# Modulate stage: number of late token tiles, and the order of the last tile transposes against the adaptive-parameter transposes

A Trainium2 kernel in raw Bass, reviewed for correctness before it was run.

## The reference

~~~python
import math
import jax
import jax.numpy as jnp
from jax import lax
import numpy as np
D_MODEL = 1024
BATCH = 1
SEQ = 1024
DEPTH = 1
GRID_W = 64
CTX_LEN = 256
RET_HEADS = 4
RET_DV = D_MODEL // (2 * RET_HEADS)
RET_DK = RET_DV // 2
HG_HEADS = 4
HG_DV = D_MODEL // (2 * HG_HEADS)
HG_DK = HG_DV
RET_QK_W = RET_HEADS * RET_DK
RET_V_W = RET_HEADS * RET_DV
HG_K_W = HG_HEADS * HG_DK
HG_V_W = HG_HEADS * HG_DV
PROJ_WIDTHS = (RET_QK_W, RET_QK_W, RET_V_W, RET_V_W, HG_K_W, HG_K_W, HG_K_W, HG_V_W, HG_V_W)
PROJ_W = sum(PROJ_WIDTHS)
CHUNK = 64
ROPE_BASE = 10000.0
EPS = 1e-6
N_EXPERTS = 32
TOP_K = 4
D_FF = D_MODEL
SWIGLU_LIMIT = 7.0
SWIGLU_ALPHA = 1.702
MOE_BLOCK = 128
kernel_name = "hybrid_retention_hgrn2_moe_dit"
def _rms(x):
    xf = x.astype(jnp.float32)
    return xf * lax.rsqrt(jnp.mean(xf * xf, axis=-1, keepdims=True) + EPS)
def rms_norm(x, w):
    return _rms(x) * w.astype(jnp.float32)
def to_heads(t, n_heads):
    b, n, _ = t.shape
    return t.reshape(b, n, n_heads, -1).transpose(0, 2, 1, 3)
def from_heads(t):
    b, h, n, d = t.shape
    return t.transpose(0, 2, 1, 3).reshape(b, n, h * d)
def axial_rope_tables(row, col):
    n_freq = RET_DK // 4
    inv = ROPE_BASE ** (-jnp.arange(n_freq, dtype=jnp.float32) / n_freq)
    ang = jnp.concatenate([row[:, None] * inv, col[:, None] * inv], axis=-1)
    return jnp.cos(ang), jnp.sin(ang)
def apply_rope(t, cos, sin):
    half = t.shape[-1] // 2
    t1, t2 = t[..., :half], t[..., half:]
    return jnp.concatenate([t1 * cos - t2 * sin, t1 * sin + t2 * cos], axis=-1)
def chunk_recurrence(q, k, v, log_a, s0):
    B, H, N, dk = q.shape
    dv = v.shape[-1]
    nc = N // CHUNK
    def to_chunks(t):
        return t.astype(jnp.float32).reshape(B, H, nc, CHUNK, t.shape[-1]).transpose(2, 0, 1, 3, 4)
    causal = jnp.tril(jnp.ones((CHUNK, CHUNK), dtype=bool))[:, :, None]
    def step(state, blk):
        qc, kc, vc, la = blk
        b = jnp.cumsum(la, axis=2)
        rel = b[:, :, :, None, :] - b[:, :, None, :, :]
        decay = jnp.exp(jnp.where(causal, rel, -jnp.inf))
        if la.shape[-1] == 1:
            scores = jnp.einsum('bhtd,bhsd->bhts', qc, kc) * decay[..., 0]
        else:
            scores = jnp.einsum('bhtsd,bhsd->bhts', qc[:, :, :, None, :] * decay, kc)
        out = (jnp.einsum('bhts,bhsv->bhtv', scores, vc)
               + jnp.einsum('bhtd,bhdv->bhtv', qc * jnp.exp(b), state))
        b_end = b[:, :, -1:, :]
        new_state = (jnp.exp(b_end[:, :, 0, :])[..., None] * state
                     + jnp.einsum('bhsd,bhsv->bhdv', kc * jnp.exp(b_end - b), vc))
        return new_state, out
    state, out = lax.scan(step, s0, (to_chunks(q), to_chunks(k), to_chunks(v), to_chunks(log_a)))
    return out.transpose(1, 2, 0, 3, 4).reshape(B, H, N, dv), state
def _flip(t):
    return jnp.flip(t, axis=2)
def bidirectional_scan(c_fwd, c_bwd, x_fwd, x_bwd):
    B, H, _, dk = c_fwd[0].shape
    dv = c_fwd[2].shape[-1]
    s0 = jnp.zeros((B, H, dk, dv), jnp.float32)
    oc_f, sc_f = chunk_recurrence(*c_fwd, s0)
    oc_b, sc_b = chunk_recurrence(*tuple(_flip(t) for t in c_bwd), s0)
    ox_f, _ = chunk_recurrence(*x_fwd, sc_f)
    ox_b, _ = chunk_recurrence(*tuple(_flip(t) for t in x_bwd), sc_b)
    return ox_f + _flip(ox_b), oc_f + _flip(oc_b)
def hybrid_mixer(u_x, u_c, w_in_l, w_out_l, lb_l, hg_norm_w_l, cos, sin, ctx_out):
    B, N, _ = u_x.shape
    C = u_c.shape[1]
    split_pts = [int(p) for p in np.cumsum(PROJ_WIDTHS)[:-1]]
    px = jnp.split(u_x @ w_in_l, split_pts, axis=-1)
    pc = jnp.split(u_c @ w_in_l, split_pts, axis=-1)
    hidx = jnp.arange(RET_HEADS, dtype=jnp.float32)
    lg_f = jnp.log1p(-(2.0 ** (-5.0 - 2.0 * hidx)))
    lg_b = jnp.log1p(-(2.0 ** (-6.0 - 2.0 * hidx)))
    def ret_qkv(p, rope):
        q = to_heads(p[0], RET_HEADS)
        k = to_heads(p[1], RET_HEADS) * (RET_DK ** -0.5)
        if rope:
            q = apply_rope(q, cos, sin)
            k = apply_rope(k, cos, sin)
        return q, k, to_heads(p[2], RET_HEADS)
    def dec(lg, n):
        return jnp.broadcast_to(lg[None, :, None, None], (B, RET_HEADS, n, 1))
    rqx, rkx, rvx = ret_qkv(px, True)
    rqc, rkc, rvc = ret_qkv(pc, False)
    ret_x, ret_c = bidirectional_scan((rqc, rkc, rvc, dec(lg_f, C)), (rqc, rkc, rvc, dec(lg_b, C)),
                                      (rqx, rkx, rvx, dec(lg_f, N)), (rqx, rkx, rvx, dec(lg_b, N)))
    def hg_dir(p, z, lb):
        q = jax.nn.silu(to_heads(p[4], HG_HEADS))
        lbh = lb.reshape(1, HG_HEADS, 1, HG_DK)
        f = lbh + (1.0 - lbh) * jax.nn.sigmoid(to_heads(z, HG_HEADS).astype(jnp.float32))
        return q, 1.0 - f, to_heads(p[7], HG_HEADS), jnp.log(f)
    hg_x, hg_c = bidirectional_scan(hg_dir(pc, pc[5], lb_l[0]), hg_dir(pc, pc[6], lb_l[1]),
                                    hg_dir(px, px[5], lb_l[0]), hg_dir(px, px[6], lb_l[1]))
    def merge(o_ret, o_hg, p):
        a = from_heads(_rms(o_ret)) * jax.nn.silu(p[3])
        b = from_heads(rms_norm(o_hg, hg_norm_w_l)) * jax.nn.silu(p[8])
        return jnp.concatenate([a, b], axis=-1) @ w_out_l
    y_x = merge(ret_x, hg_x, px)
    if ctx_out:
        return y_x, merge(ret_c, hg_c, pc)
    return y_x, None
def moe_ffn(h, router_w, router_b, w1, b1, w2, b2):
    T, D = h.shape
    logits = (h @ router_w + router_b).astype(jnp.float32)
    top_logit, top_idx = lax.top_k(logits, TOP_K)
    gates = jax.nn.softmax(top_logit, axis=-1)
    A = T * TOP_K
    flat_e = top_idx.reshape(A)
    flat_tok = jnp.arange(A, dtype=jnp.int32) // TOP_K
    order = jnp.argsort(flat_e)
    se, stok, sg = flat_e[order], flat_tok[order], gates.reshape(A)[order]
    counts = jnp.bincount(flat_e, length=N_EXPERTS)
    padded = (counts + MOE_BLOCK - 1) // MOE_BLOCK * MOE_BLOCK
    start = jnp.cumsum(counts) - counts
    pend = jnp.cumsum(padded)
    pstart = pend - padded
    dest = pstart[se] + jnp.arange(A, dtype=jnp.int32) - start[se]
    n_blocks = -(-A // MOE_BLOCK) + N_EXPERTS
    R = n_blocks * MOE_BLOCK
    row_tok = jnp.full((R,), T, jnp.int32).at[dest].set(stok)
    row_gate = jnp.zeros((R,), jnp.float32).at[dest].set(sg)
    block_e = jnp.minimum(jnp.searchsorted(pend, jnp.arange(n_blocks, dtype=jnp.int32) * MOE_BLOCK,
                                           side='right'), N_EXPERTS - 1)
    h_pad = jnp.concatenate([h, jnp.zeros((1, D), h.dtype)], axis=0)
    xb = h_pad[row_tok].reshape(n_blocks, MOE_BLOCK, D)
    def run_block(args):
        xblk, e = args
        hu = xblk @ w1[e] + b1[e]
        x_glu = jnp.minimum(hu[:, :D_FF], SWIGLU_LIMIT)
        x_lin = jnp.clip(hu[:, D_FF:], -SWIGLU_LIMIT, SWIGLU_LIMIT)
        act = x_glu * jax.nn.sigmoid(SWIGLU_ALPHA * x_glu) * (x_lin + 1.0)
        return act @ w2[e] + b2[e]
    yb = lax.map(run_block, (xb, block_e))
    y = jnp.zeros((T + 1, D), jnp.float32).at[row_tok].add(yb.reshape(R, D) * row_gate[:, None])
    return y[:T]
def setup_inputs(seed: int = 0) -> dict:
    key = jax.random.key(seed)
    ks = jax.random.split(key, 20)
    f32 = jnp.float32
    sd = D_MODEL ** -0.5
    nrm = lambda k, s: jax.random.normal(k, s, f32)
    return {
        "x": nrm(ks[0], (BATCH, SEQ, D_MODEL)),
        "c": nrm(ks[1], (BATCH, D_MODEL)),
        "ctx": nrm(ks[2], (BATCH, CTX_LEN, D_MODEL)),
        "c_ctx": nrm(ks[3], (D_MODEL,)),
        "w_ada": nrm(ks[4], (DEPTH, D_MODEL, 6 * D_MODEL)) * sd,
        "b_ada": nrm(ks[5], (DEPTH, 6 * D_MODEL)) * 0.02,
        "norm_mix_w": 1.0 + 0.02 * nrm(ks[6], (DEPTH, D_MODEL)),
        "norm_ffn_w": 1.0 + 0.02 * nrm(ks[7], (DEPTH, D_MODEL)),
        "w_in": nrm(ks[8], (DEPTH, D_MODEL, PROJ_W)) * sd,
        "w_out": nrm(ks[9], (DEPTH, D_MODEL, D_MODEL)) * sd,
        "hg_lb": nrm(ks[10], (DEPTH + 1, 2, HG_K_W)) * 0.5,
        "hg_norm_w": 1.0 + 0.02 * nrm(ks[11], (DEPTH, HG_DV)),
        "router_w": nrm(ks[12], (DEPTH, D_MODEL, N_EXPERTS)) * sd,
        "router_b": nrm(ks[13], (DEPTH, N_EXPERTS)) * 0.01,
        "w1": nrm(ks[14], (DEPTH, N_EXPERTS, D_MODEL, 2 * D_FF)) * sd,
        "b1": nrm(ks[15], (DEPTH, N_EXPERTS, 2 * D_FF)) * 0.02,
        "w2": nrm(ks[16], (DEPTH, N_EXPERTS, D_FF, D_MODEL)) * (D_FF ** -0.5),
        "b2": nrm(ks[17], (DEPTH, N_EXPERTS, D_MODEL)) * 0.02,
        "norm_final_w": 1.0 + 0.02 * nrm(ks[18], (D_MODEL,)),
    }
def reference(x, c, ctx, c_ctx, w_ada, b_ada, norm_mix_w, norm_ffn_w, w_in, w_out, hg_lb,
              hg_norm_w, router_w, router_b, w1, b1, w2, b2, norm_final_w):
    B, N, D = x.shape
    C = ctx.shape[1]
    ROWS = N // GRID_W
    row = jnp.repeat(jnp.arange(ROWS, dtype=jnp.float32), GRID_W)
    col = jnp.tile(jnp.arange(GRID_W, dtype=jnp.float32), ROWS)
    cos, sin = axial_rope_tables(row, col)
    lb_all = jnp.cumsum(jax.nn.softmax(hg_lb.astype(jnp.float32), axis=0), axis=0)
    s_c = jax.nn.silu(c.astype(jnp.float32))
    s_cc = jax.nn.silu(c_ctx.astype(jnp.float32))
    h_lat, h_ctx = x, ctx
    for l in range(DEPTH):
        last = l == DEPTH - 1
        sh1, sc1, g1, sh2, sc2, g2 = jnp.split(s_c @ w_ada[l] + b_ada[l], 6, axis=-1)
        csh1, csc1, cg1, csh2, csc2, cg2 = jnp.split(s_cc @ w_ada[l] + b_ada[l], 6, axis=-1)
        u_x = rms_norm(h_lat, norm_mix_w[l]) * (1.0 + sc1[:, None]) + sh1[:, None]
        u_c = rms_norm(h_ctx, norm_mix_w[l]) * (1.0 + csc1) + csh1
        y_x, y_c = hybrid_mixer(u_x, u_c, w_in[l], w_out[l], lb_all[l], hg_norm_w[l], cos, sin,
                                not last)
        h_lat = h_lat + g1[:, None] * y_x
        v_x = (rms_norm(h_lat, norm_ffn_w[l]) * (1.0 + sc2[:, None]) + sh2[:, None]).reshape(B * N, D)
        if last:
            y = moe_ffn(v_x, router_w[l], router_b[l], w1[l], b1[l], w2[l], b2[l])
        else:
            h_ctx = h_ctx + cg1 * y_c
            v_c = (rms_norm(h_ctx, norm_ffn_w[l]) * (1.0 + csc2) + csh2).reshape(B * C, D)
            y_all = moe_ffn(jnp.concatenate([v_c, v_x], axis=0), router_w[l], router_b[l],
                            w1[l], b1[l], w2[l], b2[l])
            h_ctx = h_ctx + cg2 * y_all[:B * C].reshape(B, C, D)
            y = y_all[B * C:]
        h_lat = h_lat + g2[:, None] * y.reshape(B, N, D)
    return rms_norm(h_lat, norm_final_w)
_drawn_inputs = setup_inputs
def setup_inputs(seed=0):
    import zlib
    import numpy as np
    out = dict(_drawn_inputs(seed))
    spreads = {}
    factors = {'hg_lb': 2.714,
     'hg_norm_w': 2.982,
     'router_b': 2.855,
     'b1': 6.587,
     'b2': 8.0,
     'norm_final_w': 2.874}
    for name, (base, spread) in spreads.items():
        noise = np.random.default_rng([zlib.crc32(name.encode()), seed]).standard_normal(out[name].shape)
        drawn = base * np.exp(spread * noise) if base else spread * noise
        out[name] = jnp.asarray(drawn.astype(out[name].dtype))
    for name, factor in factors.items():
        out[name] = (out[name] * factor).astype(out[name].dtype)
    return out
~~~

## The kernel before

This version passed the check below.

Parts that the change does not touch are left out, as marked.

~~~python
from contextlib import ExitStack
from itertools import accumulate
import numpy as np
import concourse.bass as bass
from concourse import mybir
F32 = mybir.dt.float32
F32R = mybir.dt.float32r
U32 = mybir.dt.uint32
I32 = mybir.dt.int32
ALU = mybir.AluOpType
ACT = mybir.ActivationFunctionType
AX = mybir.AxisListType
P = 128
D = 1024
KT = D // P
CTX, SEQ = 256, 1024
CT, LT = CTX // P, SEQ // P
NT = CT + LT
N = CTX + SEQ
HEADS = 4
RDK = 64
HALF = RDK // 2
ADA = 6 * D
NE = 32
TOPK = 4
EPS = 1e-6
CAP = 256
LIMIT = 7.0
PARTS = SEQ // CAP
UNITS = NE + TOPK * SEQ // CAP
SLOTS = 4
WSLOT = 2048
PIECES, RING = 12, 4
SBUF_TOP = 229344
LEVELS = [64, 32, 16, 8, 4, 2, 1]
FINE = LEVELS[2:]
EARLY = 6
O_RQ, O_RK, O_RV, O_RG, O_HQ, O_ZF, O_ZB, O_HV, O_HG = 0, 256, 512, 1024, 1536, 2048, 2560, 3072, 3584
def constants():
    p = np.arange(P)
    f = np.float32
    out = {"ident": np.eye(P, dtype=f)}
    t = np.arange(SEQ)
    inv = 10000.0 ** (-np.arange(RDK // 4) / (RDK // 4))
    ang = np.concatenate([(t // 64)[:, None] * inv, (t % 64)[:, None] * inv], 1)
    out["cos"] = np.cos(ang).astype(f).reshape(LT, P, HALF).transpose(1, 0, 2).reshape(P, LT * HALF)
    out["sin"] = np.sin(ang).astype(f).reshape(LT, P, HALF).transpose(1, 0, 2).reshape(P, LT * HALF)
    h = np.arange(HEADS)
    gf = 1.0 - 2.0 ** (-5.0 - 2.0 * h)
    gb = 1.0 - 2.0 ** (-6.0 - 2.0 * h)
    s, q = p[:, None], p[None, :]
    dec = [RDK ** -0.5 * (np.where(q >= s, gf[i] ** np.maximum(q - s, 0), 0) + np.where(q <= s, gb[i] ** np.maximum(s - q, 0), 0)) for i in h]
    out["retdecay"] = np.stack(dec, 1).astype(f)
    col = np.stack([np.stack([gf[i] ** (p + 1), gb[i] ** (P - p), RDK ** -0.5 * gf[i] ** (P - 1 - p), RDK ** -0.5 * gb[i] ** p,
                              np.where(p < RDK, gf[i] ** P, gb[i] ** P)], 1) for i in h])
    out["retcols"] = col.transpose(1, 0, 2).astype(f)
    row = np.stack([np.stack([gf[i] ** (p + 1), gb[i] ** (P - p)]) for i in h], 1).astype(f)
    out["retrows"] = np.broadcast_to(row.reshape(1, -1), (RDK, row.size)).copy()
    out["far_mask"] = ((s == q) | (s // 32 != q // 32)).astype(f)
    r, c = p[:, None] % 32, np.arange(32)[None, :]
    out["near_masks"] = np.stack([(r // (2 * hl) == c // (2 * hl)) & (r // hl != c // hl) for hl in FINE], 1).astype(f).reshape(P, -1)
    out["scanmask"] = np.tile((np.arange(SEQ // 2) % P != 0).astype(f)[None], (P, 1))
    out["earlier"] = (s < q).astype(f)
    out["tokens"] = (np.arange(LT)[None] * P + p[:, None]).astype(f)
    out["experts"] = np.tile(np.arange(NE, dtype=f)[None], (P, 1))
    place = np.arange(NE * SEQ)
    out["empty_lists"] = np.stack([SEQ + place % CAP, 0 * place], 1).astype(f)
    out["spare_rows"] = np.zeros((CAP, D), f)
    e, part = np.arange(NE)[:, None], CAP * np.arange(PARTS)[None]
    out["unit_ids"] = np.concatenate([0 * e + np.arange(UNITS)[None], e, 0 * e + part, e * SEQ + part], 1).astype(f)
    return out
def alone(engine, passed):
    engine.sem_inc(passed, 1)
class Steps:
    def __init__(self, engine, sem, base=0):
        self.engine, self.sem, self.base, self.n = engine, sem, base, 0
    def did(self, ins):
        self.n += 1
        ins.then_inc(self.sem, 1)
        return self.n
    def wait(self, n=None):
        self.engine.wait_ge(self.sem, self.base + (self.n if n is None else n))
    def link(self, ins):
        self.did(ins)
        self.wait()
class Machine:
    def __init__(self, nc, ctx):
        self.nc, self.ctx, self.sem_ctx, self.sems = nc, ctx, ctx, []
    def sb(self, name, shape, dt=F32):
        return self.ctx.enter_context(self.nc.sbuf_tensor(name, shape, dt))
    def sb_twice(self, name, shape):
        at = -(-self.nc.sbuf_base // 32) * 32
        x = self.sb(name, shape)
        return x, self.nc.alloc_sbuf_tensor_at(name + "_r", shape, F32R, offset=at)
    def ps(self, name, shape=(P, 512), dt=F32):
        return self.ctx.enter_context(self.nc.psum_tensor(name, list(shape), dt))
    def sem(self, name):
        self.sems.append(self.sem_ctx.enter_context(self.nc.semaphore(name)))
        return self.sems[-1]
    def stage(self, keep):
        self.sem_ctx, self.sems, self.stale = ExitStack(), [], keep["stale"].sems
        old = keep["stale"]
        keep["stale"] = self
        self.ctx.callback(old.sem_ctx.close)
        return self
    def clear_stale(self, g):
        for x in self.stale:
            g.sem_clear(x)
def modulate(nc, m, dram, keep):
    with ExitStack() as ctx:
        t = Machine(nc, ctx).stage(keep)
        TURNS, LATE = 3, 2
        xt = t.sb("xt", [P, NT, D])
        wa = [t.sb(f"wa{k}", [P, WSLOT]) for k in range(KT)]
        rows = t.sb("rows", [48, P])
        cols = t.sb("cols", [P, 48])
        scs = t.sb("scs", [P, 2, KT])
        square = t.sb("square", [P, D])
        ms = t.sb("ms", [P, NT])
        rstd = t.sb("rstd", [P, NT])
        eps = t.sb("eps", [P, 1])
        acol, bcol = keep["acol"], keep["bcol"]
        lbd = t.sb("lbd", [P, 8])
        adar = t.sb("adar", [2, 4, 512])
        part = t.sb("part", [P, 2, 512])
        of_row = t.sb("of_row", [P, 2, 2])
        tp = [t.ps(f"tp{i}") for i in range(TURNS)]
        pa = t.ps("pa")
        pr = [t.ps(f"pr{i}") for i in range(4)]
        x_in = [t.sem(f"x_in{i}") for i in range(NT)]
        w_ada_in = [t.sem(f"w_ada_in{k}") for k in range(KT)]
        c_in = t.sem("c_in")
        eps_set = t.sem("eps_set")
        squared = t.sem("squared")
        root_ready = t.sem("root_ready")
        normed = t.sem("normed")
        turned = t.sem("turned")
        evacuated = t.sem("evacuated")
        cols_turned = t.sem("cols_turned")
        cols_ready = t.sem("cols_ready")
        silu_part = t.sem("silu_part")
        s_ready = t.sem("s_ready")
        rows_done = t.sem("rows_done")
        rows_taken = t.sem("rows_taken")
        rows_copied = t.sem("rows_copied")
        ada_cols = t.sem("ada_cols")
        dve = t.sem("mod_dve")
        lb_part = t.sem("lb_part")
        zeroed = t.sem("mod_zeroed")
        row_set = t.sem("mod_row_set")
        part_added = t.sem("mod_part_added")
        uT, lb, oml, sc = keep["uT"], keep["lb"], keep["oml"], keep["silu"]
        ident = keep["ident"]
        block = ctx.enter_context(nc.Block())
        @block.sync
        def _(sp):
            sp.dma_start(ident[:], dram["ident"]).then_inc(keep["const_in"], 16)
            sp.dma_start(rows[0:16, :], dram["b_ada"][0, 0:2 * D].rearrange("(r p) -> r p", p=P)).then_inc(c_in, 16)
            sp.dma_start(rows[16:24, :], dram["norm_mix_w"][0].rearrange("(r p) -> r p", p=P)).then_inc(c_in, 16)
            sp.dma_start(rows[24:40, :], dram["hg_lb"].rearrange("a b (r p) -> (a b r) p", p=P)).then_inc(c_in, 16)
            sp.dma_start(sc[:, 0, :], dram["c"][0].rearrange("(p k) -> p k", k=KT)).then_inc(c_in, 16)
            sp.dma_start(sc[:, 1, :], dram["c_ctx"].rearrange("(p k) -> p k", k=KT)).then_inc(c_in, 16)
            w = dram["w_ada"][0].rearrange("(p k) n -> p k n", k=KT)
            def load_x(i):
                src = dram["ctx"][0] if i < CT else dram["x"][0]
                r = i if i < CT else i - CT
                sp.dma_start(xt[:, i, :], src[r * P:(r + 1) * P, :]).then_inc(x_in[i], 16)
            for k in range(KT):
                sp.dma_start(wa[k][:], w[:, k, 0:WSLOT]).then_inc(w_ada_in[k], 16)
                for i in range(2 * k, min(2 * k + 2, NT - LATE)):
                    load_x(i)
            for i in range(NT - LATE, NT):
                load_x(i)
            for half in range(2):
                load_value_weights(sp, dram, keep, half)
            for n in range(2):
                load_recurrence_weights(sp, dram, keep, n)
            sp.dma_start(dram["lists"], dram["empty_lists"]).then_inc(keep["emptied"], 16)
            sp.dma_start(dram["sum"][SEQ:, :], dram["spare_rows"]).then_inc(keep["emptied"], 16)
        @block.scalar
        def _(act):
            def evacuate(i):
                for b in range(2):
                    n = 2 * i + b
                    act.wait_ge(turned, n + 1)
                    act.activation(uT[:, 4 * b:4 * b + 4, i * P:(i + 1) * P], tp[n % TURNS][:].rearrange("p (k t) -> p k t", k=4), ACT.Copy).then_inc(evacuated, 1)
            act.wait_ge(c_in, 80)
            act.activation(scs[:], sc[:], ACT.Sigmoid).then_inc(silu_part, 1)
            act.wait_ge(lb_part, 1)
            act.activation(lb[:], lbd[:], ACT.Sigmoid).then_inc(keep["lb_ready"], 1)
            def root(i):
                act.wait_ge(x_in[i], 16)
                if i:
                    act.wait_ge(squared, i)
                act.activation(square[:], xt[:, i, :], ACT.Square, accum_out=ms[:, i:i + 1]).then_inc(squared, 1)
                act.wait_ge(squared, i + 1)
                act.activation(rstd[:, i:i + 1], ms[:, i:i + 1], ACT.Sqrt, scale=1.0 / D, bias=eps[:]).then_inc(root_ready, 1)
            act.wait_ge(eps_set, 1)
            for i in range(NT - LATE):
                root(i)
                if i >= 2:
                    evacuate(i - 2)
            for i in range(NT - LATE, NT):
                evacuate(i - 2)
            for i in range(NT - LATE, NT):
                root(i)
            for j in (2, 3):
                act.wait_ge(rows_done, 1 + j // 3)
                act.activation(adar[:, j, :], pr[j][0:2, :], ACT.Copy).then_inc(rows_copied, 1)
            for i in range(NT - LATE, NT):
                evacuate(i)
        @block.vector
        def _(v):
            c = Steps(v, dve)
            v.memset(eps[:], EPS).then_inc(eps_set, 1)
            v.wait_ge(silu_part, 1)
            v.tensor_tensor(sc[:], sc[:], scs[:], ALU.mult).then_inc(s_ready, 1)
            v.wait_ge(cols_turned, 1)
            v.tensor_copy(cols[:, 0:40], pa[:, 64:104]).then_inc(cols_ready, 1)
            v.wait_ge(cols_ready, 1)
            v.tensor_tensor(lbd[:], cols[:, 24:32], cols[:, 32:40], ALU.subtract).then_inc(lb_part, 1)
            v.wait_ge(keep["lb_ready"], 1)
            v.tensor_scalar(oml[:], lb[:], -1.0, 1.0, ALU.mult, ALU.add).then_inc(keep["lb_ready"], 1)
            v.memset(of_row[:], 0.0).then_inc(zeroed, 1)
            v.wait_ge(zeroed, 1)
            v.memset(of_row[:].rearrange("p b r -> p (b r)")[:, 0:4:3], 1.0).then_inc(row_set, 1)
            def norm(i):
                r = rstd[:, i:i + 1]
                v.wait_ge(root_ready, i + 1)
                c.link(v.reciprocal(r, r))
                v.tensor_scalar(xt[:, i, :], xt[:, i, :], r, None, ALU.mult).then_inc(normed, 1)
            def add_part(k):
                v.wait_ge(w_ada_in[k], 16)
                if k:
                    v.wait_ge(part_added, 2 * k)
                for b in range(2):
                    src = wa[k][:, 3 * 512:]
                    if k == 0:
                        v.tensor_scalar(part[:, b, :], src, sc[:, b, k:k + 1], None, ALU.mult).then_inc(part_added, 1)
                    else:
                        v.scalar_tensor_tensor(part[:, b, :], src, sc[:, b, k:k + 1], part[:, b, :], ALU.mult, ALU.add).then_inc(part_added, 1)
            v.wait_ge(s_ready, 1)
            for k in range(KT):
                for i in range(2 * k - 2, min(2 * k, NT - LATE)):
                    if i >= 0:
                        norm(i)
                add_part(k)
            for i in range(NT - LATE, NT):
                norm(i)
            v.wait_ge(rows_done, 1)
            for j in range(2):
                v.tensor_copy(adar[:, j, :], pr[j][0:2, :]).then_inc(rows_taken, 1)
            v.wait_ge(ada_cols, 1)
            pv = pa[:, 0:32].rearrange("p (j b) -> p j b", b=2)
            bias = cols[:, 0:16]
            c.did(v.tensor_tensor(bcol[:], pv[:, 0:8, :], bias[:, 0:8].unsqueeze(2).to_broadcast((P, 8, 2)), ALU.add))
            c.link(v.tensor_tensor(acol[:], pv[:, 8:16, :], bias[:, 8:16].unsqueeze(2).to_broadcast((P, 8, 2)), ALU.add))
            c.link(v.scalar_tensor_tensor(acol[:], acol[:], 1.0, cols[:, 16:24].unsqueeze(2).to_broadcast((P, 8, 2)), ALU.add, ALU.mult))
            c.wait()
        @block.tensor
        def _(pe):
            pe.wait_ge(keep["const_in"], 16)
            pe.wait_ge(c_in, 80)
            pe.transpose(pa[:, 64:104], rows[0:40, :], ident[0:40, 0:40]).then_inc(cols_turned, 1)
            def ada_products(k):
                pe.wait_ge(w_ada_in[k], 16)
                for j in range(3):
                    mm = pe.matmul(pr[j][0:2, :], sc[:, :, k], wa[k][:, j * 512:(j + 1) * 512], start=(k == 0), stop=(k == KT - 1))
                return mm
            def turn(i, halves=(0, 1)):
                pe.wait_ge(normed, i + 1)
                for b in halves:
                    n = 2 * i + b
                    if n >= TURNS:
                        pe.wait_ge(evacuated, n - TURNS + 1)
                    for k in range(4):
                        tt = pe.transpose(tp[n % TURNS][:, k * P:(k + 1) * P], xt[:, i, (4 * b + k) * P:(4 * b + k + 1) * P], ident[:])
                    tt.then_inc(turned, 1)
            pe.wait_ge(s_ready, 1)
            for k in range(KT):
                mm = ada_products(k)
                if k == KT - 1:
                    mm.then_inc(rows_done, 1)
                for i in range(2 * k - 2, min(2 * k, NT - LATE)):
                    if i >= 0:
                        turn(i)
            pe.wait_ge(row_set, 1)
            pe.wait_ge(part_added, 2 * KT)
            for b in range(2):
                mm = pe.matmul(pr[3][0:2, :], of_row[:, b, :], part[:, b, :], start=(b == 0), stop=(b == 1))
            mm.then_inc(rows_done, 1)
            turn(NT - 2)
            turn(NT - 1, (0,))
            pe.wait_ge(cols_ready, 1)
            pe.wait_ge(rows_taken, 2)
            pe.wait_ge(rows_copied, 2)
            for j in range(16):
                tt = pe.transpose(pa[:, 2 * j:2 * j + 2], adar[0:2, j // 4, j % 4 * P:(j % 4 + 1) * P], ident[0:2, 0:2])
            tt.then_inc(ada_cols, 1)
            turn(NT - 1, (1,))
def load_recurrence_weights(sp, dram, keep, n):
    h, i = divmod(n, 3)
    at = h * P + (O_ZF, O_ZB, O_HQ)[i]
    sp.dma_start(keep["h_W"][n % 2], dram["w_in"][0].rearrange("(k p) n -> p k n", p=P)[:, :, at:at + P]).then_inc(keep["h_w_in"][n % 2], 16)
def load_value_weights(sp, dram, keep, half):
    w = dram["w_in"][0].rearrange("(k p) n -> p k n", p=P)[:, half * (KT // 2):(half + 1) * (KT // 2), O_HV:O_HV + 512]
    sp.dma_start(keep["slots"][2 + half][:].rearrange("p (k n) -> p k n", k=KT // 2), w).then_inc(keep["hv_w_in"][half], 16)
def hgrn2(nc, m, dram, keep):
    with ExitStack() as ctx:
        t = Machine(nc, ctx).stage(keep)
        HT = LT // 2
        HALF_TILE = LEVELS[0]
        HN = HT * P
        NL = len(LEVELS)
        DIFF = 8 * (NL - 1)
        NF, FB = len(FINE), 2 * FINE[0]
        KH = KT // 2
        GROUPS, PAIR = 8, 2 * P
        EARLY_FIRST = 2
        FIRST_ROWS = 4
        row_of = lambda x: NT - EARLY + (x + EARLY - 4) % EARLY
        slots, slots_r, uT, ulo, uhi, ident = keep["slots"], keep["slots_r"], keep["uT"], keep["uT_r"], keep["uhi"], keep["ident"]
        AN = CTX + HN
        at = lambda name, size, offset, dt=F32R: nc.alloc_sbuf_tensor_at(name, [P, size], dt, offset=offset)
        STEP = P + 1
        A_at = keep["rqk_at"] - 64
        keyA = [at(f"h_keyA{d}", AN, A_at + 4 * AN * d, F32) for d in range(2)]
        cumA = at("h_cumA", AN, A_at + 8 * AN, F32)
        aheadA = at("h_aheadA", AN // P * STEP, A_at + 12 * AN, F32)
        B_at = A_at + 12 * AN + 4 * (AN // P * STEP) + 8
        keyB = [[at(f"h_keyB0{d}", HN, B_at + 4 * HN * d, F32) for d in range(2)]]
        cumB = [at("h_cumB0", HN, B_at + 8 * HN, F32)]
        aheadB = [at("h_aheadB0", HT * STEP, B_at + 12 * HN, F32)]
        assert B_at + 12 * HN + 4 * HT * STEP <= keep["rqk_at"] + 4 * NT * HEADS * P
        last_sig = at("h_last_sig", SEQ, B_at, F32)
        early_at = -(-nc.sbuf_base // 32) * 32
        kdec = [t.sb(f"h_kdec{d}", [P, N]) for d in range(2)]
        ktok0 = t.sb("h_ktok", [P, NT, P])
        ktok = [ktok0[:], kdec[0][:].rearrange("p (i n) -> p i n", n=P)]
        scan = t.sb("h_scan", [P, HN])
        early_hi = [at(f"h_early{i}", WSLOT, early_at + 4 * WSLOT * i) for i in range(2)]
        keep["early_hi"] = early_hi
        wk_at = nc.sbuf_base
        wk = t.sb("h_wk", [P, NL + 1, HN])
        wq_at = nc.sbuf_base
        wq = t.sb("h_wq", [P, NL, HN])
        first_at = nc.sbuf_base
        state = [t.sb(f"h_state{d}", [P, LT + 1, P]) for d in range(2)]
        keyB.append([t.sb(f"h_keyB1{d}", [P, HN]) for d in range(2)])
        cumB.append(t.sb("h_cumB1", [P, HN]))
        aheadB.append(t.sb("h_aheadB1", [P, HT * STEP]))
        first_pad = t.sb("h_pad", [P, PAIR])
        first_end = nc.sbuf_base
        st = [t.sb(f"h_st{i}", [P, P]) for i in range(2)]
        picked = t.sb("h_picked", [P, NF, FB])
        middle = t.sb("h_middle", [P, 2, 2, LT])
        near = [t.sb(f"h_near{i}", [P, FB]) for i in range(2)]
        val = t.sb("h_val", [P, NT, P])
        total = t.sb("h_total", [P, 2, NT])
        sq = t.sb("h_sq", [P, P])
        ms = t.sb("h_ms", [P, LT])
        power = t.sb("h_power", [P, HT])
        bound = t.sb("h_bound", [P, HEADS, 2, 3])
        far = t.sb("h_far", [P, P])
        masks = t.sb("h_masks", [P, NF, FB])
        nw = t.sb("h_nw", [P, P])
        qdec = [slots[2][:, d * SEQ:(d + 1) * SEQ] for d in range(2)]
        q = slots[3][:, 0:SEQ]
        gate = slots[3][:, SEQ:].rearrange("p (i n) -> p i n", n=P)
        gate_row = slots[3][:, SEQ:]
        vhi = [at(f"h_vhi{i}", WSLOT, wk_at + 4 * WSLOT * i) for i in range(2)]
        vout = [at(f"h_vout{i}", 512, wq_at + 4 * 512 * i, F32) for i in range(4)]
        g_raw = [slots[0], at("h_graw", WSLOT, first_at, F32)]
        g_lo = [slots_r[0], at("h_glo", WSLOT, first_at)]
        g_hi = [slots_r[1], at("h_ghi", WSLOT, first_at + 4 * WSLOT)]
        MADE = [2, 1]
        gout = [at(f"h_gout{i}", PAIR, first_at + 8 * WSLOT + 4 * PAIR * i, F32) for i in range(2)]
        assert first_at + 8 * WSLOT + 8 * PAIR <= first_end and early_at + 8 * WSLOT <= wk_at
        W, w_in = keep["h_W"], keep["h_w_in"]
        Wlo = [slots_r[0][:, i * D:(i + 1) * D].rearrange("p (k n) -> p k n", k=KT) for i in range(2)]
        Whi = [slots_r[1][:, i * D:(i + 1) * D].rearrange("p (k n) -> p k n", k=KT) for i in range(2)]
        pj = [t.ps(f"h_pj{i}") for i in range(2)]
        ps = [t.ps(f"h_ps{i}") for i in range(4)]
        po = t.ps("h_po")
        tb = [t.ps("h_tb"), po]
        ups = ps + tb
        names = """const_in dve power_set bounds u_high u_low vw_high vw_low v_done v_copied val_in cw_high cw_low z_done z_copied z_sig logf
        q_done q_sig q_ready gw_high gw_low g_done g_copied g_in g_tanh g_sig gate_part gate_ready
        cumulated ahead_set middles keys_ready exped totals dec_ready turned ktok_ready u_done states lev_sum lev_sub lev_exp lev_mul lev_ready s_done
        picked st_ready o_done squared mean_ready root_ready o_ready early_high early_low rows_done rows_taken""".split()
        S = {x: t.sem("h_" + x) for x in names}
        v_out = [t.sem(f"h_v_out{i}") for i in range(4)]
        g_out = [t.sem(f"h_g_out{i}") for i in range(2)]
        gw_in = [t.sem(f"h_gw_in{i}") for i in range(2)]
        RNG = [(0, CTX), (CTX, CTX + 512), (CTX + 512, N)]
        MADE_ROWS = [(0, P), (P, CTX)] + RNG[1:]
        assert nc.sbuf_base <= A_at
        block = ctx.enter_context(nc.Block())
        def chunk_used(e, n):
            h, i = divmod(n, 3)
            sem, count = (("z_done", 6 * h + 3), ("z_done", 6 * h + 6), ("q_done", 2 * h + 2))[i]
            e.wait_ge(S[sem], count)
        def values_out(e):
            for i in range(4):
                e.wait_ge(v_out[i], 16 * ((NT - i + 3) // 4))
        def gates_out(e, n):
            for i in range(2):
                e.wait_ge(g_out[i], 16 * (n // 2))
        def group(h, i):
            return i if h == 0 else LT + GROUPS * h + i
        def group_read(e, n):
            if GROUPS <= n < GROUPS + LT:
                e.wait_ge(S["g_copied"], LT + n - GROUPS + 1)
                return
            h, i = divmod(n if n < GROUPS else n - LT, GROUPS)
            if i < 6:
                e.wait_ge(S["z_copied"], 6 * h + i + 1)
            else:
                e.wait_ge(S["q_ready"], 2 * h + i - 5)
        def key_pieces(h, d):
            return (keyA[d][:], slice(0, AN)), (keyB[h % 2][d][:], slice(AN, N))
        def cum_pieces(h):
            return (cumA[:], slice(0, AN)), (cumB[h % 2][:], slice(AN, N))
        def ahead_pieces(h):
            return tuple((x[:].rearrange("p (i n) -> p i n", n=STEP), part) for x, part in ((aheadA, slice(0, AN)), (aheadB[h % 2], slice(AN, N))))
        def latent_key(h, d, half):
            return keyB[h % 2][d][:] if half else keyA[d][:, CTX:]
        def latent_cum(h, half):
            return cumB[h % 2][:] if half else cumA[:, CTX:]
        def latent_ahead(h, half):
            x = ahead_pieces(h)[half][0]
            return x[:, :, 0:P] if half else x[:, CT:, 0:P]
        def tiles(x):
            return x.rearrange("p (i n) -> p i n", n=P)
        def gate_tanh(h):
            return last_sig[:] if h == HEADS - 1 else kdec[1][:, 0:SEQ]
        def gate_bank(x):
            return ps[x % 4] if x < LT else pj[x % 2]
        def view(x, hl):
            return x.rearrange("p (b f n) -> p b f n", f=2, n=hl)
        @block.sync
        def _(sp):
            def store_values(x):
                sp.wait_ge(S["v_copied"], x + 1)
                sp.dma_start(dram["hg_values"][x * P:(x + 1) * P, :], vout[x % 4][:]).then_inc(v_out[x % 4], 16)
            def load_values(h):
                if h == 0:
                    values_out(sp)
                else:
                    sp.wait_ge(S["o_done"], LT * h)
                sp.dma_start(val[:], dram["hg_values"].rearrange("(i p) n -> p i n", p=P)[:, :, h * P:(h + 1) * P]).then_inc(S["val_in"], 16)
            def load_gate_weights(pair):
                if pair == 0:
                    chunk_used(sp, 1)
                    chunk_used(sp, 2)
                c = O_HG + PAIR * pair
                sp.dma_start(g_raw[pair][:].rearrange("p (k n) -> p k n", k=KT), dram["w_in"][0].rearrange("(k p) n -> p k n", p=P)[:, :, c:c + PAIR]).then_inc(gw_in[pair], 16)
            def store_gates(x):
                pair, i = divmod(x, LT)
                sp.wait_ge(S["g_copied"], x + 1)
                sp.dma_start(dram["hg_gates"][i * P:(i + 1) * P, pair * PAIR:(pair + 1) * PAIR], gout[x % 2][:]).then_inc(g_out[x % 2], 16)
            def load_gate(h):
                gates_out(sp, LT * (1 + h // 2))
                if h:
                    sp.wait_ge(keep["merged_out"], 16 * h)
                sp.dma_start(gate, dram["hg_gates"].rearrange("(i p) n -> p i n", p=P)[:, :, h * P:(h + 1) * P]).then_inc(S["g_in"], 16)
            def load_chunk(n):
                if n >= 2:
                    chunk_used(sp, n - 2)
                if n in (3, 4):
                    sp.wait_ge(S["g_done"], LT)
                load_recurrence_weights(sp, dram, keep, n)
            def store(h):
                sp.wait_ge(S["o_ready"], LT * (h + 1))
                sp.dma_start(dram["merged"].rearrange("(i p) n -> p i n", p=P)[:, :, (HEADS + h) * P:(HEADS + h + 1) * P], gate).then_inc(keep["merged_out"], 16)
            load_gate_weights(1)
            sp.dma_start(masks[:].rearrange("p a b -> p (a b)"), dram["near_masks"]).then_inc(S["const_in"], 16)
            sp.dma_start(far[:], dram["far_mask"]).then_inc(S["const_in"], 16)
            sp.dma_start(scan[:], dram["scanmask"]).then_inc(S["const_in"], 16)
            sp.dma_start(nw[:], dram["hg_norm_w"].to_broadcast((P, P))).then_inc(S["const_in"], 16)
            for x in range(FIRST_ROWS):
                store_values(x)
            load_chunk(2)
            for x in range(FIRST_ROWS, NT - 2):
                store_values(x)
            load_gate_weights(0)
            for x in range(NT - 2, NT):
                store_values(x)
            load_values(0)
            for x in range(LT):
                store_gates(x)
            load_chunk(3)
            load_chunk(4)
            store_gates(LT)
            store_gates(LT + 1)
            load_gate(0)
            for x in range(LT + 2, 2 * LT):
                store_gates(x)
            for h in range(HEADS):
                if h + 1 < HEADS:
# ... lines 501 to 987 left out
        def _(v):
# ... lines 989 to 1063 left out
            def states(h, d):
# ... lines 1065 to 1070 left out
                U = lambda i: ups[3 * d + i // 4][:, (i % 4) * P:(i % 4 + 1) * P]
# ... lines 1072 to 1177 left out
ROW_JOBS = [O_RQ, O_RV, O_RG]
# ... lines 1179 to 1182 left out
def project_retention(nc, m, dram, keep):
    with ExitStack() as ctx:
        t = Machine(nc, ctx).stage(keep)
        KH = KT // 2
# ... lines 1187 to 1199 left out
        S = {x: t.sem("p_" + x) for x in names}
        w_in = keep["p_w_in"]
        JOBS = [(keep["rqk"], 0, NT - EARLY), (keep["rv"], 0, NT), (keep["rg"], CT, NT)]
        BASE = [0, NT - EARLY, 2 * NT - EARLY, 2 * NT - EARLY + LT]
        sc = keep["silu"]
        acc = keep["rg"][:].rearrange("p i n -> p (i n)")
        LANDS = 4
        land = [keep["rv"][:].rearrange("p i n -> p (i n)")[:, (i + 1) * D:(i + 2) * D] for i in range(LANDS)]
        ada_in = [t.sem(f"p_ada_in{i}") for i in range(LANDS)]
        CHUNKS = 4 * KT
# ... lines 1210 to 1346 left out
def retention(nc, m, dram, keep):
    with ExitStack() as ctx:
# ... lines 1349 to 1367 left out
        S = {x: t.sem("r_" + x) for x in names}
# ... lines 1369 to 1509 left out
        def _(v):
            c = Steps(v, S["dve"])
            def states(h):
# ... lines 1513 to 1516 left out
                U = lambda b, i: pu[i // 4][b * RDK:(b + 1) * RDK, (i % 4) * P:(i % 4 + 1) * P]
                X = lambda b, j: s_[b * RDK:(b + 1) * RDK, j, :]
# ... lines 1519 to 1549 left out
def route(nc, m, dram, keep):
    with ExitStack() as ctx:
        t = Machine(nc, ctx).stage(keep)
        XS = 5
# ... lines 1554 to 1609 left out
        S = {n: t.sem("o_" + n) for n in names}
# ... lines 1611 to 1620 left out
        NCONST = 8
# ... lines 1622 to 2088 left out
def experts(nc, m, dram, keep):
    with ExitStack() as ctx:
        t = Machine(nc, ctx).stage(keep)
        NB = CAP // P
        KH = KT // 2
# ... lines 2094 to 2120 left out
        S = {n: t.sem("e_" + n) for n in names}
# ... lines 2122 to 2125 left out
        FIRST, GROUPS = 2, 8
        ACC_OF = [0, 1, 2, 0]
        Y_ACC = [1, 2]
# ... lines 2129 to 2135 left out
        STEP = {1: [2, 2, 2, 2], 2: [1, 1, 1, 1, 2, 2]}
        AFTER = {nb: list(accumulate(s)) for nb, s in STEP.items()}
        TURN_STEP = {1: STEP[1], 2: [1, 1, 0, 0, 3, 3]}
        TURNED = {nb: list(accumulate(s)) for nb, s in TURN_STEP.items()}
        ACT_GROUP = {1: [0, 1], 2: [2, 3]}
        ROW_GROUP = {1: [2, 3], 2: [4, 5]}
# ... lines 2142 to 2259 left out
        def _(pe):
            n_units = units_of(pe)
            def turn(src, at, bank):
                for k in range(4):
                    tt = pe.transpose(tb[bank][:, k * P:(k + 1) * P], src[:, (4 * at + k) * P:(4 * at + k + 1) * P], ident[:])
# ... lines 2265 to 2270 left out
            for r in range(FIRST):
                turn(xg[0], r, r % 2).then_inc(S["turned"], 1)
            keep_warm(8)
            with pe.Fori(0, n_units) as u:
                cnt = count_of(pe, u)
                base = u * GROUPS + FIRST
                def body(nb):
                    def bank_free(g):
                        pe.wait_ge(S["lo_made"], base + (AFTER[nb][g - 2] if g >= 2 else 0))
                    def turn_rows(b, r, g):
                        bank_free(g)
                        turn(xg[b], r, g % 2).then_inc(S["turned"], TURN_STEP[nb][g])
                    def turn_act(hf):
                        g = ACT_GROUP[nb][hf]
                        pe.wait_ge(S["act_ready"], u * 2 + (hf + 1))
                        bank_free(g)
                        turn(lin[:, 0, :], 0, g % 2).then_inc(S["turned"], TURN_STEP[nb][g])
                    def three(out, hi, lo, k, c, wh, wl, last, first=False):
                        pe.matmul(out, hi[:, k, c], wh, start=first, stop=False)
# ... lines 2290 to 2571 left out
IN = ["x", "c", "ctx", "c_ctx", "w_ada", "b_ada", "norm_mix_w", "norm_ffn_w", "w_in", "w_out", "hg_lb",
      "hg_norm_w", "router_w", "router_b", "w1", "b1", "w2", "b2", "norm_final_w"]
def build(nc, dram, stages=99):
    with ExitStack() as ctx:
        m = Machine(nc, ctx)
        dram["ada_rows"] = nc.dram_tensor("ada_rows", [1, 4 * D], F32, kind="Internal").ap()
        dram["v_rows"] = nc.dram_tensor("v_rows", [SEQ, D], F32, kind="Internal").ap()
        dram["sum"] = nc.dram_tensor("sum", [SEQ + CAP, D], F32, kind="Internal").ap()
        dram["lists"] = nc.dram_tensor("lists", [NE * SEQ, 2], F32, kind="Internal").ap()
        dram["hg_values"] = nc.dram_tensor("hg_values", [N, HEADS * P], F32, kind="Internal").ap()
        dram["hg_gates"] = nc.dram_tensor("hg_gates", [SEQ, HEADS * P], F32, kind="Internal").ap()
        dram["merged"] = nc.dram_tensor("merged", [SEQ, D], F32, kind="Internal").ap()
# ... lines 2584 to 2617 left out
def kernel(**inputs):
# ... lines 2619 to 2622 left out
    for prefix, names, source in (("in_", IN, inputs), ("c_", None, constants())):
        for name in names or source:
            a = np.ascontiguousarray(source[name])
            arrays[prefix + name] = a
            dram[name] = nc.dram_tensor(prefix + name, list(a.shape), mybir.dt.from_np(a.dtype), kind="ExternalInput").ap()
    dram["out"] = nc.dram_tensor("out", [1, SEQ, D], F32, kind="ExternalOutput").ap()
# ... lines 2629 to 2632 left out
~~~

## The change

The modulate stage normalises ten token tiles and turns them into `uT` while the `w_ada` weights stream in. The change keeps only one tile for the tail (`LATE = 1`), so tile 8 is loaded, normalised and turned inside the weight loop, where the engines have room. The tail becomes simpler: `turn` always does both halves, and the remaining tile is turned completely before the sixteen small transposes that build the scale and shift columns.

~~~diff
--- before.py
+++ after.py
@@ -108,9 +108,9 @@
             g.sem_clear(x)
 def modulate(nc, m, dram, keep):
     with ExitStack() as ctx:
         t = Machine(nc, ctx).stage(keep)
-        TURNS, LATE = 3, 2
+        TURNS, LATE = 3, 1
         xt = t.sb("xt", [P, NT, D])
         wa = [t.sb(f"wa{k}", [P, WSLOT]) for k in range(KT)]
         rows = t.sb("rows", [48, P])
         cols = t.sb("cols", [P, 48])
@@ -266,11 +266,11 @@
                 pe.wait_ge(w_ada_in[k], 16)
                 for j in range(3):
                     mm = pe.matmul(pr[j][0:2, :], sc[:, :, k], wa[k][:, j * 512:(j + 1) * 512], start=(k == 0), stop=(k == KT - 1))
                 return mm
-            def turn(i, halves=(0, 1)):
+            def turn(i):
                 pe.wait_ge(normed, i + 1)
-                for b in halves:
+                for b in range(2):
                     n = 2 * i + b
                     if n >= TURNS:
                         pe.wait_ge(evacuated, n - TURNS + 1)
                     for k in range(4):
@@ -288,17 +288,16 @@
             pe.wait_ge(part_added, 2 * KT)
             for b in range(2):
                 mm = pe.matmul(pr[3][0:2, :], of_row[:, b, :], part[:, b, :], start=(b == 0), stop=(b == 1))
             mm.then_inc(rows_done, 1)
-            turn(NT - 2)
-            turn(NT - 1, (0,))
+            for i in range(NT - LATE, NT):
+                turn(i)
             pe.wait_ge(cols_ready, 1)
             pe.wait_ge(rows_taken, 2)
             pe.wait_ge(rows_copied, 2)
             for j in range(16):
                 tt = pe.transpose(pa[:, 2 * j:2 * j + 2], adar[0:2, j // 4, j % 4 * P:(j % 4 + 1) * P], ident[0:2, 0:2])
             tt.then_inc(ada_cols, 1)
-            turn(NT - 1, (1,))
 def load_recurrence_weights(sp, dram, keep, n):
     h, i = divmod(n, 3)
     at = h * P + (O_ZF, O_ZB, O_HQ)[i]
     sp.dma_start(keep["h_W"][n % 2], dram["w_in"][0].rearrange("(k p) n -> p k n", p=P)[:, :, at:at + P]).then_inc(keep["h_w_in"][n % 2], 16)
~~~

## The check

The check is the build for the chip, then a run in the instruction-level simulator with its race detector on. The run must end, and the outputs must be finite and agree with the reference within bounds. The ways it can end:

A. it passes
B. a data race: two accesses to the same memory (SBUF, PSUM or DRAM) that nothing orders, a PSUM bank conflict among them
C. a semaphore race: a wait that different increments can meet, or an increment or clear that is not ordered with a wait and can change what the wait sees
D. deadlock or hang: instructions wait on each other for ever, whether the build finds the cycle, the simulator stops, or the run times out
E. NaN or inf turns up in an output or on the way
F. wrong values: finite, but they differ from the reference by more than the check allows
G. a read of memory that was never written or still holds another tile's data, or an access out of bounds
H. the build refuses the kernel: no space, an operand or instruction that the hardware rules do not allow, or a check of the builder such as low-precision accumulation
I. the chip stops the program with an error

## The review, before the run

Constants: NT = 10, KT = 8, TURNS = 3. `LATE` goes from 2 to 1, and four engine programs take their ranges from it.

**Loads (sync).** The loop `range(2 * k, min(2 * k + 2, NT - LATE))` loads tiles 0–8, and the tail loads tile 9. Each tile has its own semaphore `x_in[i]`. Safe.

**Norms (vector).** `range(2 * k - 2, min(2 * k, NT - LATE))` gives 0,1 / 2,3 / 4,5 / 6,7 for k = 1..4, 8 for k = 5, and nothing after. The tail does 9. `normed` reaches 10, in tile order. Safe.

**Turns (tensor).** The range is the same: tiles 0–8 in the loop and 9 in the tail. `turned` reaches 20.

**Evacuations (scalar).** This place deserves the least trust, because the diff does not touch these loops although they depend on `LATE`.
- The first loop runs i = 0..8: `root(i)`, then `evacuate(i - 2)` for i ≥ 2. That covers roots 0–8 and evacuations 0–6.
- The second loop, `for i in range(NT - LATE, NT): evacuate(i - 2)`, runs only for i = 9 and evacuates 7.
- The third loop does `root(9)`.
- The last loop, again `range(NT - LATE, NT)`, evacuates 9.

Tile 8 is never evacuated. With `LATE = 2` the four pieces gave 0–5, then 6,7, then 8,9, which is complete. The lag of two tiles matched `LATE` only while both were 2.

**Does the gap hang?** Before `evacuate(9)`, `evacuated` stands at 16.
- `turn(8)`: n = 16 needs 14, and n = 17 needs 15. Both are met by tiles 6 and 7.
- `turn(9)`: n = 18 needs 16, which is met. It writes `tp[0]`, whose old content n = 15 was taken by the sixteenth evacuation.
- Scalar then waits `turned` ≥ 19, reads `tp[0]` and raises `evacuated` to 17.
- n = 19 needs 17, which is met. It writes `tp[1]` over n = 16, which nobody read.
- Scalar waits `turned` ≥ 20 and reads `tp[1]`.

`evacuated` ends at 18 and no wait asks for more. Scalar's copies of `pr[2]` and `pr[3]` wait only on `rows_done`, and the tensor side of that does not wait for tile 9, so there is no cycle. The counts let the missing tile pass silently.

**Banks and races.** Tensor writes and scalar reads of the same `tp` bank are always ordered by `turned` and `evacuated`. The unread n = 16 and n = 17 contents are overwritten or abandoned by tensor alone. No collision or unordered pair appears. `normed`, `turned` and `evacuated` each have one incrementing engine.

**Adaptive columns.** The sixteen transposes into `pa` still follow `cols_ready`, `rows_taken` 2 and `rows_copied` 2. Vector reads `pa` after `ada_cols`. Turning tile 9 first changes only the order. Safe.

**Consequence.** `uT[:, :, 1024:1152]` (tile 8, the seventh latent tile) has no writer. `modulate` is the stage that fills `uT`, so nothing earlier put values there. The next stage works on the whole of `uT`; its last column range is `(CTX + 512, N)` = (768, 1280), which contains the missing columns. The simulator holds NaN in unwritten SBUF, so the modulated operands for that tile become NaN. From there it reaches the projections, the recurrence states and the output.

The cause is a read of unwritten memory. What the simulator shows for it is NaN in the first instruction that scales `uT`, so E and G are close. Finite wrong values would need stale finite bytes under `uT`, and nothing in the code shown puts any there.

**Build.** No shape, operand or allocation changes. Safe.

A 2%, B 2%, C 1%, D 3%, E 52%, F 3%, G 36%, H 1%, I 0%.

Forecast: E

## The result

The version read memory that it had not written, or went out of bounds.

~~~text
RuntimeError: Attempt to read data for sbuf tensor uT (id: 20) accessed memory that's partially uninitialized
~~~

## The repair

A later version passed the same check. Against the failing version:

~~~diff
--- before.py
+++ after.py
@@ -194,20 +194,20 @@
                     act.wait_ge(squared, i)
                 act.activation(square[:], xt[:, i, :], ACT.Square, accum_out=ms[:, i:i + 1]).then_inc(squared, 1)
                 act.wait_ge(squared, i + 1)
                 act.activation(rstd[:, i:i + 1], ms[:, i:i + 1], ACT.Sqrt, scale=1.0 / D, bias=eps[:]).then_inc(root_ready, 1)
             act.wait_ge(eps_set, 1)
             for i in range(NT - LATE):
                 root(i)
                 if i >= 2:
                     evacuate(i - 2)
-            for i in range(NT - LATE, NT):
-                evacuate(i - 2)
+            for i in range(NT - LATE - 2, NT - LATE):
+                evacuate(i)
             for i in range(NT - LATE, NT):
                 root(i)
             for j in (2, 3):
                 act.wait_ge(rows_done, 1 + j // 3)
                 act.activation(adar[:, j, :], pr[j][0:2, :], ACT.Copy).then_inc(rows_copied, 1)
             for i in range(NT - LATE, NT):
                 evacuate(i)
         @block.vector
         def _(v):
~~~

## Why

The fault is an unchanged loop in the scalar program, which the new value of `LATE` makes one tile short.

With NT = 10 and `TURNS, LATE = 3, 1`, the scalar engine's evacuations come from three places:

- `for i in range(NT - LATE):` runs i = 0..8 and calls `evacuate(i - 2)` for i ≥ 2, so it evacuates tiles 0–6.
- `for i in range(NT - LATE, NT):` with `evacuate(i - 2)` runs only i = 9, so it evacuates tile 7.
- The last loop over the same range calls `evacuate(i)` for i = 9, so it evacuates tile 9.

Tile 8 is missing. With `LATE = 2` the three places gave 0–5, 6–7 and 8–9. The middle loop has to drain the two tiles by which evacuation lags behind `root`. It was written with a trip count of `LATE`, which is right only when `LATE` is also two.

`evacuate(i)` is the only writer of `uT[..., i * P:(i + 1) * P]` in the modulate stage. Columns 1024 to 1151 of `uT` therefore stay unwritten, while every other column is written.

No semaphore notices. Each `evacuate` waits for `turned` at n + 1, and the tensor engine does raise it to 20. The tensor engine's strictest wait on `evacuated` is for 17, at n = 19. The scalar engine has made 16 increments by the end of tile 7, and the first half of tile 9 supplies the seventeenth. That increment stood for n = 16 in the old numbering, but the counter does not know which tile was copied. The transposed halves n = 16 and n = 17 are never read out of PSUM.

The run goes on until an instruction reads `uT` over a range that includes the missing columns. The tool then reports "Attempt to read data for sbuf tensor uT (id: 20) accessed memory that's partially uninitialized". The word "partially" fits a range that mixes written tiles with tile 8.

The repair changes only the middle loop: `for i in range(NT - LATE - 2, NT - LATE):` with `evacuate(i)`. For `LATE = 1` it runs tiles 7 and 8, and for `LATE = 2` tiles 6 and 7, so the trip count is now the lag of two whatever `LATE` is. All ten tiles are written once and in order, and `evacuated` reaches 20. No cycle is added: tile 8 is turned in the tensor loop at k = 5, before the tail, its normalisation waits for `root(8)`, and its two halves wait for `evacuated` at 14 and 15, which tile 6 and the first half of tile 7 supply; all of these stand earlier in the scalar program. This cures the fault, because the missing data is now produced.

The rest of the change is not to blame. The repaired version keeps `LATE = 1`, the simplified `turn` and the full turn of the last tile before the sixteen small transposes, and it passed.

The message does not name the instruction or engine that made the read, and the code that reads `uT` is mostly left out. Which reader came first is not settled.

## On a chip

Yes, by the code: no instruction of the modulate stage puts tile 8's values into `uT`, so the seventh latent tile would be computed from whatever bytes lay there, and the scan in both directions would carry the error to other tokens. What SBUF would hold at that place is supported by nothing shown, so whether the output is NaN or finite and wrong is open; not run on a chip.

## The review in hindsight

The review found the cause. The step that decided it was listing the scalar loops although the diff does not touch them: "The second loop, `for i in range(NT - LATE, NT): evacuate(i - 2)`, runs only for i = 9 and evacuates 7", and from there "Tile 8 is never evacuated". It also showed with numbers why no wait hangs on the gap, and gave the columns 1024 to 1151.

It chose the wrong letter, E instead of G (52% against 36%). The step that went wrong is "What the simulator shows for it is NaN in the first instruction that scales `uT`". It assumed that the unwritten bytes would be read and passed on as NaN. The tool stopped at the read itself. The review had itself written that "The cause is a read of unwritten memory", and a range such as its (768, 1280) mixes written and unwritten columns. The kernel's code alone did not decide between a refusal at the read and NaN further on, but it did show that the first event would be the read of an unwritten range, which is what G describes.

## What to carry to other kernels

When a constant that splits a loop into a body and a tail changes, expand every loop that uses it on every engine, unchanged ones included, and list the indices each covers. A drain loop for a software lag must take its trip count from the lag, not from another constant that happens to be equal. A counting semaphore does not show which tile was skipped: here, by the count, every wait on `turned` and `evacuated` is met with 18 of 20 evacuations, and what gave it away in the run was the later read of the unwritten columns.
